# A change to a kernel

A Trainium2 kernel in raw Bass. Each change is traced through the code before it is run; then its result is given, and at the end why.

## The inputs

From the reference program:

~~~python
D_MODEL = 1024
BATCH = 1
SEQ = 1024
DEPTH = 2
DEC_BATCH = 1
DEC_SEQ = 32
PAST_LEN = 512
CHUNK = 64
CONV_W = 4
A_HEADS = 8
A_DK = 128
A_DV = 128
A_QK = A_HEADS * A_DK
A_VW = A_HEADS * A_DV
A_CONV_CH = 2 * A_QK + A_VW
B_HEADS = 16
B_HD = 64
B_W = B_HEADS * B_HD
BAND_CHUNKS = 8
BAND_ROWS = BAND_CHUNKS * CHUNK
MAX_REL = 128
C_HEADS = 8
C_DK = 128
C_DV = 256
C_QK = C_HEADS * C_DK
C_VW = C_HEADS * C_DV
GATE_RANK = 16
GATE_TAU = 16.0
GLA_BLOCK = 16
MEM_LEN = 256
M_HEADS = 4
M_HD = 128
M_W = M_HEADS * M_HD
EPS = 1e-6
L0_SPLITS = (A_CONV_CH, A_HEADS, A_HEADS, A_VW, B_W, B_W, B_W, B_W)
L1_SPLITS = (C_QK, C_QK, C_VW, GATE_RANK, C_VW)
L0_IN = sum(L0_SPLITS)
L1_IN = sum(L1_SPLITS)
kernel_name = 'hybrid_streaming_encoder_step'
~~~

The reference program's inputs, by name, type and shape:

~~~text
x_prompt: float32 [1, 1024, 1024]
x_sample: float32 [1, 32, 1024]
mem_prompt: float32 [1, 256, 1024]
state_l0_gdn_conv: float32 [1, 3, 3072]
state_l0_gdn: float32 [1, 8, 128, 128]
cache_l0_band_k: float32 [1, 512, 16, 64]
cache_l0_band_v: float32 [1, 512, 16, 64]
cache_l0_mem_k: float32 [1, 256, 4, 128]
cache_l0_mem_v: float32 [1, 256, 4, 128]
state_l1_gla: float32 [1, 8, 128, 256]
cache_l1_mem_k: float32 [1, 256, 4, 128]
cache_l1_mem_v: float32 [1, 256, 4, 128]
l0_norm_g: float32 [1024]
l0_w_in: float32 [1024, 8208]
l0_conv_w: float32 [4, 3072]
l0_a_log: float32 [8]
l0_dt_bias: float32 [8]
l0_a_onorm_g: float32 [128]
l0_b_q_g: float32 [64]
l0_b_k_g: float32 [64]
l0_b_rel_bias: float32 [16, 257]
l0_w_out: float32 [2048, 1024]
l0_mnorm_g: float32 [1024]
l0_mem_norm_g: float32 [1024]
l0_w_mkv: float32 [1024, 1024]
l0_mk_g: float32 [128]
l0_w_mq: float32 [1024, 1024]
l0_mq_g: float32 [128]
l0_w_mo: float32 [512, 1024]
l1_norm_g: float32 [1024]
l1_w_in: float32 [1024, 6160]
l1_w_gate_up: float32 [16, 1024]
l1_gate_bias: float32 [1024]
l1_c_onorm_g: float32 [256]
l1_w_out: float32 [2048, 1024]
l1_mnorm_g: float32 [1024]
l1_mem_norm_g: float32 [1024]
l1_w_mkv: float32 [1024, 1024]
l1_mk_g: float32 [128]
l1_w_mq: float32 [1024, 1024]
l1_mq_g: float32 [128]
l1_w_mo: float32 [512, 1024]
~~~

## The kernel

This version passes the check below. Parts that the changes do not touch are left out, as marked.

~~~python
import math
from contextlib import ExitStack
import concourse.bass as bass
from concourse import mybir
F32 = mybir.dt.float32
ACT = mybir.ActivationFunctionType
ALU = mybir.AluOpType
AX = mybir.AxisListType
ds = bass.ds
D = 1024
KD = D // 128
NP, NS = 1024, 32
NTOK = NP + NS
TILES = 9
PAD = TILES * 128
CHUNK = 64
# ... lines 17 to 22 left out
NEG = -1e30
# ... lines 24 to 38 left out
def load_ahead(sp, loads):
    for buf, src, loaded in loads:
        sp.dma_start(buf, src).then_inc(loaded, 16)
# ... lines 42 to 56 left out
def turn_input(nc, ident, ones, eps, x_in, xT, gain, hT, ahead):
    with ExitStack() as ctx:
        def sb(n, shape):
            return ctx.enter_context(nc.sbuf_tensor("turn_" + n, shape, F32))
# ... lines 61 to 76 left out
        with nc.Block() as block:
# ... lines 78 to 108 left out
            def _(act):
                act.dma_start(g[:, :], gain.rearrange("(k p) -> p k", p=128), allow_slow_non_contiguous=True).then_inc(g_ld, 16)
                act.preload_act_table_set("natural_log_exp_and_others")
                def turned(t):
# ... lines 113 to 115 left out
                    act.activation(xT[:, :, cols(t)], TX[:, t % 2, :, 0:rows(t)], ACT.Copy).then_inc(x_act, 1)
                act.wait_ge(consts, 1)
                for t in range(TILES):
# ... lines 119 to 125 left out
                    act.activation(rs[0:r, t:t + 1], rs[0:r, t:t + 1], ACT.Exp, scale=-0.5).then_inc(rs_ok, 1)
# ... lines 127 to 130 left out
            def _(pool):
                pool.memset(ident[:, :], 0.0).then_inc(cleared, 1)
# ... lines 133 to 157 left out
H_A = 8
GC = 384
LEVELS = 6
# ... lines 161 to 165 left out
def gdn(nc, ident, ones, eps, hT, W, w_ld, w_in, conv_w, conv_state, a_log, dt_bias, onorm_g, state_in,
        gate_rows, o_dram, conv_p, conv_s, state_p, state_s, mem, mem_layers, mem_T, xT, xT_dram, OF, S3, ahead):
    with ExitStack() as ctx:
        def sb(name, shape):
            return ctx.enter_context(nc.sbuf_tensor("gdn_" + name, shape, F32))
# ... lines 171 to 175 left out
        causal = sb("causal", [128, 128])
        level = sb("level", [128, LEVELS, 128])
# ... lines 178 to 181 left out
        U = sb("U", [128, 3, 3 + NP + 3 + CHUNK])
        zraw = sb("zraw", [128, NTOK])
        conv = sb("conv", [128, 3, NP + 3 + CHUNK])
        act3 = sb("act3", [128, 3, PAD])
        zs = xT[:, 7, 0:NTOK]
        GB = sb("GB", [128, PAD])
        EG = sb("EG", [128, PAD])
        dec = xT[:, 0, :].rearrange("p (t n) -> p t n", n=128)
# ... lines 190 to 195 stand in the diff
        KR = xT[:, 4, :].rearrange("p (t n) -> p t n", n=128)
        KE = xT[:, 5, :].rearrange("p (t n) -> p t n", n=128)
        KZ = sb("KZ", [128, 2, TILES, 128])
# ... lines 199 to 202 left out
        tap = sb("tap", [128, NP + 3 + CHUNK])
        cwv = sb("cwv", [128, 7])
        Ub = sb("Ub", [128, 2, 128])
        S, Sn = S3[:, 0:2, :], S3[:, 2, :]
# ... lines 207 to 210 left out
        gn = sb("gn", [128, TILES])
        kss, qss, kin, rk, cc, negc, epsq = (sb(n, [128, TILES]) for n in ("kss", "qss", "kin", "rk", "cc", "negc", "epsq"))
# ... lines 213 to 216 left out
        P3 = ctx.enter_context(nc.psum_tensor("gdn_P3", [128, 3, 512], F32))
        X3 = ctx.enter_context(nc.psum_tensor("gdn_X3", [128, 3, 512], F32))
# ... lines 219 to 236 left out
        p_step, tok_done, st_g, x_st, o_padded = sem("p_step"), sem("tok_done"), sem("st_g"), sem("x_st"), sem("o_padded")
# ... lines 238 to 241 left out
        gb_ld = sem("gb_ld")
# ... lines 243 to 248 left out
        next_g, diffs, dec_ok = sem("next_g"), sem("diffs"), sem("dec_ok")
        kk_done, qk_done, at_ok, qk_ok = sem("kk_done"), sem("qk_done"), sem("at_ok"), sem("qk_ok")
        masked, tt_ok, tm_ok = sem("masked"), sem("tt_ok"), sem("tm_ok")
        v_done, v_out, x_done = sem("v_done"), sem("v_out"), sem("x_done")
# ... lines 253 to 263 left out
        FILL_NEXT = {"turn": 8, "k": 4, "q": 4, "qk": 3, "v": 3, "level": 3, "chain": 2, "ws": 2, "su": 1}
        FILL_LAST = {"turn": 4, "k": 4, "q": 4, "qk": 3, "v": 3, "level": 2, "chain": 2, "ws": 2, "su": 0}
        PROJ_ENDS = [8 * (m + 1) for m in range(12)]
        MEM_ENDS = [16 * x + 12 + 4 * m for x in range(4) for m in range(2)]
        def places(fill):
            def steps_at(place, n=0):
# ... lines 270 to 274 left out
                if place == "level":
                    return at + fill["level"] * n
                at += fill["level"] * LAST + fill["chain"]
                return at + (fill["ws"] + fill["su"]) * n
# ... lines 279 to 284 stand in the diff
            return col[:, 3 * g:3 * g + 3].unsqueeze(2).broadcast_to([128, 3, 128])
        def chunk(c):
            t, a = (c // 2, c % 2)
            return t, a, slice(64 * a, 64 * a + 64), slice(64 - 64 * a, 128 - 64 * a)
# ... lines 289 to 294 stand in the diff
                def load_w(n, j, col):
# ... lines 296 to 301 stand in the diff
                    sp.dma_start(state_s[ds(h, 1), :, :].rearrange("o d v -> d (o v)"), Sn[:, :]).then_inc(st_s, 16)
                def store_tails(h):
                    sp.wait_ge(tail_out, h + 1)
                    for j in (1, 2, 0):
                        col = h * 128 + 1024 * j
                        sp.dma_start(conv_p[:, ds(col, 128)], tailsT[3 * j:3 * j + 3, :]).then_inc(st_tail, 16)
                        sp.dma_start(conv_s[:, ds(col, 128)], tailsT[9 + 3 * j:12 + 3 * j, :]).then_inc(st_tail, 16)
                def store_out(h):
                    sp.wait_ge(o_fin, h * 3 + 3)
                    sp.dma_start(o_dram[ds(h * 128, 128), 0:NP], OF[:, 0:NP]).then_inc(st_o, 16)
                    sp.dma_start(o_dram[ds(h * 128, 128), NP:NTOK], OF[:, NP:NTOK]).then_inc(st_o, 16)
# ... lines 313 to 329 left out
                sp.dma_start(alog[:, :], a_log.unsqueeze(1)).then_inc(ld_small, 16)
                sp.dma_start(dtb[:, :], dt_bias.unsqueeze(1)).then_inc(ld_small, 16)
                sp.dma_start(onorm[:, :], onorm_g.unsqueeze(1)).then_inc(ld_small, 16)
# ... lines 333 to 339 left out
                for k in range(KD):
                    sp.dma_start(xT_dram[128 * k:128 * k + 128, :], xT[:, k, 0:NTOK]).then_inc(x_st, 16)
                sp.dma_start(sall[:, :, :], state_in.rearrange("h d v -> d h v")).then_inc(ld_state, 16)
                next_w(0, 0)
                next_w(0, 1)
                sp.wait_ge(d_step, 5)
# ... lines 346 to 351 stand in the diff
                for l in range(2):
                    for m in range(2):
                        sp.dma_start(mem_T[l].rearrange("(k p) t -> p k t", p=128)[:, :, 128 * m:128 * m + 128],
# ... lines 355 to 358 left out
                with sp.Fori(1, H_A - 1) as h:
# ... lines 360 to 401 left out
            def _(pe):
# ... lines 403 to 440 left out
                def head(h, more, before):
# ... lines 442 to 454 left out
                    for g in range(3):
                        for t in range(3):
                            c = 384 * g + 128 * t
                            mm = pe.transpose(X3[:, g, 128 * t:128 * t + 128], act3[:, 1, c:c + 128], ident[:, :])
                        mm.then_inc(k_turn, 1)
                    wait(pe, o_add, h * TILES)
                    for g in range(3):
# ... lines 462 to 470 stand in the diff
                    for g in range(3):
                        pe.wait_ge(k_rows, h * 3 + g + 1)
                        for t in range(3):
                            c = 384 * g + 128 * t
                            mm = pe.transpose(X3[:, g, 128 * t:128 * t + 128], act3[:, 0, c:c + 128], ident[:, :])
                        mm.then_inc(q_turn, 1)
                    fill(FILL["qk"])
                    for g in range(3):
                        pe.wait_ge(q_sq, h * 3 + g + 1)
                        for t in range(3):
                            c = 384 * g + 128 * t
                            mm = pe.matmul(X3[:, g, 128 * t:128 * t + 128], act3[:, 1, c:c + 128], act3[:, 0, c:c + 128],
# ... lines 483 to 486 left out
                    for g in range(3):
                        pe.wait_ge(qk_ok, h * 3 + g + 1)
                        for t in range(3):
                            c = 384 * g + 128 * t
                            mm = pe.transpose(X3[:, g, 128 * t:128 * t + 128], act3[:, 2, c:c + 128], ident[:, :])
                        mm.then_inc(v_turn, 1)
                    pe.wait_ge(tails_ok, h * 2 + 2)
                    pe.transpose(X3[0:18, 2, GC:GC + 128], tails[:, :], ident[:, :]).then_inc(v_turn, 1)
                    for l in range(1, LEVELS):
                        for g in range(3):
# ... lines 497 to 504 stand in the diff
                            pe.wait_ge(v_out, h * 15 + 3 * (l - 1) + g + 1)
                            if l == 1:
                                pe.wait_ge(vb_ok, h * 3 + g + 1)
# ... lines 508 to 515 stand in the diff
                    for g in range(3):
                        pe.wait_ge(tt_ok, h * 18 + 3 * LAST + g + 1)
                        for t in range(3 * g, 3 * g + 3):
                            mm = pe.matmul(P3[:, g, 128 * (t - 3 * g):128 * (t - 3 * g) + 128], KE[:, t, :], TT[:, t, :],
                                           start=True, stop=True)
                        mm.then_inc(w_done, 1)
                        for t in range(3 * g, 3 * g + 3):
                            mm = pe.matmul(X3[:, g, 128 * (t - 3 * g):128 * (t - 3 * g) + 128], TT[:, t, :], VB[:, t, :],
# ... lines 524 to 529 left out
                    for c in range(N):
                        t, a, P, _ = chunk(c)
# ... lines 532 to 548 left out
                        pe.matmul(X3[:, 2, 0:128], KZ[:, a, t, :], Ub[:, t % 2, :], start=True, stop=True).then_inc(su_done, 1)
                        if ends_tile(c):
# ... lines 551 to 554 left out
                            pe.matmul(P3[:, t % 2, 0:128], QK[:, t, :], Ub[:, t % 2, :], start=True, stop=True).then_inc(o_done, 1)
# ... lines 556 to 591 left out
                for q, (row, p0) in enumerate(((G, 0), (beta, 32), (eg, 0), (egl, 0))):
                    for t in range(TILES):
                        c = (q * TILES + t) * H_A
                        bank = pb if p0 else px
                        mm = pe.transpose(bank[:, c:c + H_A], row[:, 128 * t:128 * t + 128], ident[p0:p0 + H_A, p0:p0 + H_A])
                mm.then_inc(tok_done, 1)
                first_tile(8)
# ... lines 599 to 605 stand in the diff
            @block.scalar
            def _(act):
                def proj_copy(n, m):
# ... lines 609 to 613 left out
                    else:
# ... lines 615 to 620 left out
                        if c0 + w > NP:
                            w = NP - c0
                            act.activation(dst[:, 0:w], pj[:, m % 2, 0:w], ACT.Copy)
                            dst = U[:, j, 6 + NP:6 + NTOK]
                            act.activation(dst, pj[:, m % 2, w:w + NS], ACT.Copy).then_inc(proj_out, 1)
                            return
                    act.activation(dst, pj[:, m % 2, 0:w], ACT.Copy).then_inc(proj_out, 1)
                def mem_copy(i):
# ... lines 629 to 632 left out
                        act.wait_ge(tails_ok, H_A * 2)
                    else:
                        act.wait_ge(mk_st[m], 16 * x)
# ... lines 636 to 642 stand in the diff
                    FILL = FILL_NEXT if more else FILL_LAST
                    steps_at = places(FILL)
                    def jobs(steps):
# ... lines 646 to 650 left out
                    def silu_of(j, sem, value):
                        act.wait_ge(sem, value)
                        act.activation(act3[:, j, 0:NP], conv[:, j, 0:NP], ACT.Silu).then_inc(silu, 1)
                        act.activation(act3[:, j, NP:CW], conv[:, j, NP + 3:], ACT.Silu).then_inc(silu, 1)
# ... lines 655 to 676 left out
                    for g in range(3):
                        act.wait_ge(q_turn, h * 3 + g + 1)
                        for t in range(3):
                            s = act.activation(VV[:, 3 * g + t, :], X3[:, g, 128 * t:128 * t + 128], ACT.Square,
                                               accum_out=qss[:, 3 * g + t:3 * g + t + 1])
                        s.then_inc(q_sq, 1)
                    act.preload_act_table_set("natural_log_exp_and_others")
                    wait(act, vb_ok, h * 3)
# ... lines 685 to 691 stand in the diff
                    for l in range(1, LEVELS):
                        for g in range(3):
# ... lines 694 to 700 stand in the diff
                        act.activation(WQ[:, 3 * g:3 * g + 3, 0:4:3, :],
                                       P3[:, g, 0:GC].rearrange("p (t s n) -> p t s n", t=3, s=2), ACT.Copy).then_inc(w_out, 1)
                    jobs(steps_at("chain", 0))
                    act.wait_ge(q_sq, h * 3 + 3)
                    for c in range(N):
                        t, a, P, X = chunk(c)
                        act.wait_ge(ws_done, h * N + c + 1)
                        act.activation(OI[P, t, :], X3[X, c % 2, 0:128], ACT.Copy).then_inc(inter_ok, 1)
                        jobs(steps_at("chain", c + 1) - FILL["su"])
                        if c % 2 == 0 and c:
                            u = t - 1
                            act.wait_ge(o_add, h * TILES + u + 1)
                            act.activation(VV[:, u, :], OI[:, u, :], ACT.Square, accum_out=oss[:, u:u + 1]).then_inc(o_sq, 1)
                        if c in (8, 14):
# ... lines 715 to 718 left out
                            act.activation(rs[:, 3 * g:3 * g + 3], rs[:, 3 * g:3 * g + 3], ACT.Exp, scale=-0.5).then_inc(o_rs, 1)
# ... lines 720 to 728 left out
                    act.activation(rs[:, 6:9], rs[:, 6:9], ACT.Exp, scale=-0.5).then_inc(o_rs, 1)
# ... lines 730 to 734 left out
                act.activation(alog[:, :], alog[:, :], ACT.Exp).then_inc(a_step, 1)
# ... lines 736 to 742 left out
                act.activation(e[:, 0:NTOK], e[:, 0:NTOK], ACT.Exp, scale=-1.0).then_inc(a_step, 1)
# ... lines 744 to 746 left out
                act.activation(b[:, 0:NTOK], ab[32:32 + H_A, 0:NTOK], ACT.Exp, scale=-1.0).then_inc(a_step, 1)
# ... lines 748 to 751 left out
                act.activation(beta[:, 0:NTOK], b[:, 0:NTOK], ACT.Exp, scale=-1.0).then_inc(a_step, 1)
                proj_copy(0, 4)
                act.wait_ge(ld_mem, 64)
                act.wait_ge(x_st, KD * 16)
# ... lines 756 to 761 left out
                act.activation(mss[:, 1, :], mss[:, 1, :], ACT.Exp, scale=-0.5).then_inc(m_rs, 1)
                proj_copy(0, 5)
                act.wait_ge(m_rs, 1)
                for m in range(2):
                    act.activation(M[m], M[m], ACT.Copy, scale=mss[:, 1, m:m + 1]).then_inc(m_scaled, 1)
                proj_copy(0, 6)
                act.wait_ge(d_step, 5)
                act.activation(eg, G, ACT.Exp).then_inc(a_step, 1)
                proj_copy(0, 7)
                act.wait_ge(d_step, 6)
                act.activation(egl, egl, ACT.Exp).then_inc(a_step, 1)
# ... lines 773 to 779 left out
                with act.Fori(1, H_A - 1) as h:
# ... lines 781 to 783 left out
            def _(dve):
                def next_gates(n):
                    wait(dve, diffs, n * TILES)
                    dve.tensor_copy(gn[:, :], tok[:, ds(n, 1), 0, :].rearrange("p o t -> p (o t)")).then_inc(next_g, 1)
# ... lines 788 to 795 stand in the diff
                    dve.wait_ge(o_turn, h * 3 + g + 1)
                    dve.wait_ge(silu_z, h + 1)
                    if g == 0:
                        wait(dve, st_o, h * 32)
                    dve.scalar_tensor_tensor(OF[:, c0:c0 + w], P3[:, 2, 0:w], onorm[:, 0:1], zs[:, c0:c0 + w],
                                             ALU.mult, ALU.mult).then_inc(o_fin, 1)
                def head(h, more, before):
                    wait(dve, params, h * 5)
                    dve.tensor_copy(cwc[:, :, :], taps[:, :, :].rearrange("p (j h) s -> p h j s", j=3)[:, ds(h, 1), :, :]
                                    .rearrange("p o j s -> p (o j) s")).then_inc(params, 1)
                    wait(dve, kz_ok, h * 6)
                    dve.tensor_copy(cur[:, :, :], tok[:, ds(h, 1), 1:3, :].rearrange("p o q t -> p (o q) t")).then_inc(params, 1)
                    for a in range(2):
                        P = slice(64 * a, 64 * a + 64)
                        dve.tensor_copy(cz[P, a, :], tok[P, ds(h, 1), 3, :].rearrange("p o t -> p (o t)")).then_inc(params, 1)
# ... lines 811 to 838 left out
                    dve.tensor_tensor(cc[:, :], cur[:, 0, :], kin[:, :], ALU.mult).then_inc(k_coef, 1)
                    dve.wait_ge(k_coef, h * 4 + 3)
                    wait(dve, masked, h * 18)
                    for g in range(3):
# ... lines 843 to 864 stand in the diff
                        dve.tensor_tensor(g3(VB, g), p3(X3, g), by_token(rk, g), ALU.mult).then_inc(vb_ok, 1)
                    wait(dve, st_tail, h * 96)
                    dve.tensor_copy(tailsT[:, :], X3[0:18, 2, GC:GC + 128]).then_inc(tail_out, 1)
# ... lines 868 to 877 stand in the diff
                    dve.wait_ge(q_eps, h * 2 + 1)
                    dve.tensor_scalar(epsq[:, :], epsq[:, :], EPS * 128.0, None, ALU.mult).then_inc(q_eps, 1)
                    for g in range(3):
                        dve.wait_ge(u0_done, h * 3 + g + 1)
                        dve.tensor_tensor(g3(CU, g), p3(X3, g), by_token(cc, g), ALU.mult).then_inc(cu_ok, 1)
# ... lines 883 to 894 left out
                    for c in range(N):
                        t, a, P, _ = chunk(c)
# ... lines 897 to 914 left out
                        if ends_tile(c):
                            dve.wait_ge(o_done, h * TILES + t + 1)
                            dve.wait_ge(inter_ok, h * N + c + 1)
                            dve.tensor_tensor(OI[:, t, :], OI[:, t, :], P3[:, t % 2, 0:128], ALU.add).then_inc(o_add, 1)
# ... lines 919 to 943 left out
                step(dve.tensor_tensor(egl[:, :].rearrange("p (c n) -> p c n", n=CHUNK), last,
                                       G[:, :].rearrange("p (c n) -> p c n", n=CHUNK), ALU.subtract))
                dve.wait_ge(x_st, KD * 16)
# ... lines 947 to 949 left out
                for m in range(2):
                    for r in range(2):
                        dve.wait_ge(m_turn, 2 * m + r + 1)
                        for l in range(2):
                            dve.tensor_tensor(mT[l][m][:, 4 * r:4 * r + 4, :], X3[:, 2 - r, :].rearrange("p (k n) -> p k n", k=4),
                                              mg[:, l, 4 * r:4 * r + 4].unsqueeze(2).broadcast_to([128, 4, 128]),
                                              ALU.mult).then_inc(m_ok, 1)
                dve.wait_ge(tok_done, 1)
                places_of = tok[:, :, :, :].rearrange("p h q t -> p q t h")
                by_place = [bank[:, 0:4 * TILES * H_A].rearrange("p (q t h) -> p q t h", q=4, t=TILES) for bank in (px, pb)]
# ... lines 960 to 965 stand in the diff
                    difference(0, t)
                head(0, True, False)
                with dve.Fori(1, H_A - 1) as h:
# ... lines 969 to 972 left out
            def _(pool):
# ... lines 974 to 977 left out
                pool.memset(fresh[:, :].rearrange("p (c n) -> p c n", n=CHUNK)[:, :, 0:1], 0.0).then_inc(cleared, 1)
                pool.memset(GB[:, CW:PAD], 0.0)
                pool.memset(act3[:, :, CW:PAD], 0.0)
                pool.memset(U[:, :, 0:3], 0.0)
                pool.memset(U[:, :, NP + 6 + NS:], 0.0).then_inc(padded, 1)
                pool.memset(causal[:, :], 0.0).then_inc(p_step, 1)
                pool.memset(level[:, :, :], 0.0).then_inc(p_step, 1)
                pool.wait_ge(p_step, 2)
                pool.affine_select(out=causal[:, :], in_=causal[:, :], compare_op=ALU.is_ge, fill=NEG, base=0,
                                   pattern=[[1, 128]], channel_multiplier=-1).then_inc(p_step, 1)
                for l in range(LEVELS):
# ... lines 989 to 995 stand in the diff
                    pool.affine_select(out=v, in_=v, compare_op=ALU.is_ge, fill=0.0, base=0,
                                       pattern=[[-2 * s, nb], [0, s]], channel_multiplier=1).then_inc(p_step, 1)
# ... lines 998 to 1003 stand in the diff
                def taps_v(n):
                    wait(pool, v_taps, n * 2)
                    wait(pool, conv_v, n * 7)
                    pool.tensor_copy(cwv[:, :], taps[:, 16:24, :][:, ds(n, 1), :].rearrange("p o s -> p (o s)")).then_inc(v_taps, 1)
                    pool.wait_ge(v_taps, n * 2 + 1)
                    pool.tensor_tensor(U[:, 2, NP + 3:NP + 6], cwv[:, 4:7], ones[:, 0:3], ALU.mult).then_inc(v_taps, 1)
                def conv_values(n, steps):
                    w = NP + 3 + CHUNK
                    for i in steps:
# ... lines 1013 to 1019 left out
                        if i == 0 or i % 2:
                            dst = tap if i else conv[:, 2, :]
                            pool.tensor_tensor(dst[:, 0:w], U[:, 2, k:k + w], cwv[:, k:k + 1].broadcast_to([128, w]),
# ... lines 1023 to 1025 left out
                def head(h, more, before):
                    wait(pool, ws_done, h * N)
                    wait(pool, s_ok, h * N)
                    pool.tensor_copy(Ss[:, :], sall[:, ds(h, 1), :].rearrange("p o n -> p (o n)")).then_inc(ss_ok, 1)
                    if before:
                        scale_out(h - 1, 2)
                    pool.wait_ge(params, h * 5 + 4)
# ... lines 1033 to 1043 stand in the diff
                                pool.tensor_tensor(WQ[:, 3 * g:3 * g + 3, 1:3, :].rearrange("p t s n -> p t (s n)"),
# ... lines 1045 to 1062 stand in the diff
                    scale_out(h, 0)
                    if more:
                        conv_values(h + 1, range(3, 7))
                    scale_out(h, 1)
# ... lines 1067 to 1073 stand in the diff
                pool.wait_ge(m_st, 64)
                head(0, True, False)
                with pool.Fori(1, H_A - 1) as h:
# ... lines 1077 to 1082 left out
BAND = 9 * CHUNK
# ... lines 1084 to 1089 left out
def band(nc, ident, ones, eps, hT, W, w_ld, w_in, q_g, k_g, rel_bias, cache_k, cache_v, bias_rows,
# ... lines 1091 to 1093 left out
    with ExitStack() as ctx:
        def sb(n, shape):
            return ctx.enter_context(nc.sbuf_tensor("band_" + n, shape, F32))
# ... lines 1097 to 1130 left out
        for at, w in ((768, 384), (768 + 384 * (H_A - 1), 288)):
# ... lines 1132 to 1146 left out
        eo_ld, x_ld, x_st = [[sem("eo_ld0"), sem("eo_ld0b")], [sem("eo_ld1")], [sem("eo_ld2")]], [sem("x_ld0"), sem("x_ld1")], [sem("x_st0"), sem("x_st1")]
# ... lines 1148 to 1204 left out
        def by_halves(buf, u, at=0):
            w = halves(u)
            return buf[:, at:at + keys(u)].rearrange("p (b n) -> p b n", b=len(w))
        with nc.Block() as block:
            @block.sync
            def _(sp):
                def load_w(n, j):
                    sp.dma_start(W[:, BAND_SLOT[j], :, :], w_cols[:, :, ds(n * 128 + COL[j], 128)]).then_inc(w_ld[j], 16)
                def load_keys(n):
                    sp.dma_start(ckr[:, :, :], cache_k.rearrange("(m p) d -> p m d", p=128)[:, :, ds(n * 128, 128)]).then_inc(ck_ld, 16)
                def load_values(n, p):
                    sp.dma_start(VC[p][:, :, :], cache_v.rearrange("(m p) d -> p m d", p=128)[:, :, ds(n * 128, 128)]).then_inc(vc_ld, 16)
# ... lines 1217 to 1256 left out
                def pair(n, p, more, values):
# ... lines 1258 to 1262 left out
                    sp.dma_start(o_dram[ds(n * 128 + 1024, 128), :], OF[:, :]).then_inc(st_o, 16)
# ... lines 1264 to 1267 left out
                for x, g in enumerate((q_g, k_g)):
                    for e in range(2):
                        sp.dma_start(g2[64 * e:64 * e + 64, x:x + 1], g.unsqueeze(1)).then_inc(g_ld, 16)
# ... lines 1271 to 1295 left out
                sp.wait_ge(x_st[0], 6 * 16)
                sp.wait_ge(x_st[1], 6 * 16)
# ... lines 1298 to 1431 left out
            def _(act):
# ... lines 1433 to 1447 left out
                def take(n, p, m):
# ... lines 1449 to 1451 left out
                    if kind in FAST:
# ... lines 1453 to 1459 left out
                        act.activation(fast_place(target(p, x), UNITS_OF[u], kind), src[:, 0:fast_width(UNITS_OF[u], kind)],
                                       ACT.Copy).then_inc(act_out, 1)
# ... lines 1462 to 1479 left out
                    elif kind == "ko":
                        wait(act, st_k, n * 32)
                        act.activation(KO[0:NS, 4, :], src[0:NS, 0:128], ACT.Copy).then_inc(act_out, 1)
                    elif kind == "ck":
                        wait(act, s_done, (n - 1) * UNITS)
                        act.activation(CK[p][:, :], src, ACT.Copy).then_inc(act_out, 1)
                    else:
# ... lines 1487 to 1490 left out
                        act.activation(VT[p][:, t0:t1, :], src[:, 0:128 * (t1 - t0)].rearrange("p (t n) -> p t n", n=128),
                                       ACT.Copy).then_inc(act_out, 1)
# ... lines 1493 to 1500 left out
                def sigmoid(n, p, step):
# ... lines 1502 to 1508 left out
                    if step == 1:
                        act.activation(s, s, ACT.Exp, scale=-1.0).then_inc(z_act, 1)
                    elif step == 2:
                        act.activation(s, s, ACT.Ln, bias=1.0).then_inc(z_act, 1)
                    else:
                        act.wait_ge(z_log, n + 1)
                        act.activation(s, s, ACT.Exp).then_inc(z_act, 1)
                def pair(n, p, more):
# ... lines 1517 to 1530 left out
                    def copy_turned(u):
# ... lines 1532 to 1537 left out
                        act.activation(ET[:, u % 2, 0:w], PT[:, 0:w], ACT.Copy).then_inc(et_a, 1)
# ... lines 1539 to 1564 left out
            def _(dve):
# ... lines 1566 to 1598 left out
                def normalise(n, p, s, h):
# ... lines 1600 to 1603 left out
                    if s == 4:
                        for e in range(2):
                            P = slice(64 * e, 64 * e + 64)
# ... lines 1607 to 1612 left out
                    else:
                        for e in range(2):
                            P, c0 = slice(64 * e, 64 * e + 64), SPLIT * h + 256 * u
# ... lines 1616 to 1628 left out
                def pair(n, p, more, again=True):
# ... lines 1630 to 1666 left out
                    def gate(u):
# ... lines 1668 to 1676 left out
                        for e in range(2):
                            P = slice(64 * e, 64 * e + 64)
# ... lines 1679 to 1780 left out
SPLIT = 512
# ... lines 1782 to 1798 left out
        mm = pe.matmul(bank[:, 0:w], left(name, k), right(name, k, unit[0], w),
                       start=name in ("P1", "P5", "P2") and k == 0, stop=k == FAST_K - 1, skip_group_check=True)
# ... lines 1801 to 1814 left out
        elif name in ("P6", "P3", "P7"):
# ... lines 1816 to 1879 left out
def gla(nc, ident, ones, eps, hT, W, w_ld, w_in, w_up, gate_bias, onorm_g, state_in, o_dram, state_p, state_s,
# ... lines 1881 to 1883 left out
    with ExitStack() as ctx:
        def sb(n, shape):
            return ctx.enter_context(nc.sbuf_tensor("gla_" + n, shape, F32))
# ... lines 1887 to 1890 left out
        seen = sb("seen", [128, 128])
# ... lines 1892 to 1910 left out
        AT = sb("AT", [128, TILES, 128])
        CB = AT[:, :, :].rearrange("p t n -> p (t n)")[:, 0:CW]
        KT = sb("KT", [128, TILES, 128])
        S = sb("S", [128, 2, DV_C])
# ... lines 1915 to 1925 left out
        X = ctx.enter_context(nc.psum_tensor("gla_X", [128, 3, 512], F32))
# ... lines 1927 to 1934 left out
        eo_ld, x_ld, x_st = [[sem("eo_ld0"), sem("eo_ld0b")], [sem("eo_ld1")], [sem("eo_ld2")]], [sem("x_ld0"), sem("x_ld1")], [sem("x_st0"), sem("x_st1")]
# ... lines 1936 to 1943 left out
        at_done, at_ok, kt_done, kt_ok = sem("at_done"), sem("at_ok"), sem("kt_done"), sem("kt_ok")
# ... lines 1945 to 1954 left out
        ROUNDS = [(PP, (0, 1)), (X[:, 2, :], (2, 3)), (O[:, 0, :], (4, 5)), (O[:, 1, :], (6, 7)), (PP, (8,))]
# ... lines 1956 to 1991 left out
        with nc.Block() as block:
# ... lines 1993 to 2066 left out
            def _(pe):
# ... lines 2068 to 2098 left out
                def turn_values(h, r):
                    bank, tiles = ROUNDS[r]
# ... lines 2101 to 2220 left out
            def _(act):
# ... lines 2222 to 2231 left out
                def values_out(h, r):
                    bank, tiles = ROUNDS[r]
# ... lines 2234 to 2512 left out
def early_o(sp, o_dram, o_early, o_ld, c, k0=0, k1=8):
# ... lines 2514 to 2557 left out
def finish_layer(nc, l, ident, ones, eps, hT, Wb, late_ld, rest_ld, w_out, w_mq, w_mo, mnorm_g, mq_g, o_dram,
# ... lines 2559 to 2561 left out
    with ExitStack() as ctx:
        def sb(n, shape):
            return ctx.enter_context(nc.sbuf_tensor(f"fin{l}_{n}", shape, F32))
        sem = semaphores(nc, ctx, f"fin{l}_")
        xT = sb("xT", [128, KD, NTOK])
        R = sb("R", [128, KT_ * NTOK])
# ... lines 2568 to 2580 left out
        ps = ctx.enter_context(nc.psum_tensor(f"fin{l}_ps", [128, 8, 512], F32))
# ... lines 2582 to 2659 left out
        with nc.Block() as block:
# ... lines 2661 to 2717 left out
            def _(pe):
# ... lines 2719 to 2748 left out
                for b, (n, r) in enumerate(BLOCKS):
# ... lines 2750 to 2760 left out
                    for u, unit_ in enumerate(UNITS_OF):
                        for name in FAST:
# ... lines 2763 to 2768 left out
                            bank = ps[:, step % 2, :]
# ... lines 2770 to 3293 left out
def hybrid_streaming_encoder_step(nc, x_prompt, x_sample, mem_prompt, state_l0_gdn_conv, state_l0_gdn,
# ... lines 3295 to 3306 left out
    gate_rows = scratch("gate_rows", [H_A, PAD])
# ... lines 3308 to 3313 left out
    with ExitStack() as ctx:
        ident = ctx.enter_context(nc.sbuf_tensor("ident", [128, 128], F32))
# ... lines 3316 to 3325 left out
        with nc.sbuf_tensor("o_last", [128, PAD], F32) as o_last, nc.sbuf_tensor("S3", [128, 3, 128], F32) as S3:
            with nc.sbuf_tensor("x_kept", [128, KD, PAD], F32) as x_kept:
# ... lines 3328 to 3365 left out
    outs = [nc.dram_tensor(f"out_{i}_dram", shape, _mybir.dt.from_np(_np.dtype("float32")), kind="ExternalOutput").ap()
            for i, shape in enumerate(_OUTS)]
# ... lines 3368 to 3370 left out
~~~

## The check

Each version is built for the chip and then run in the instruction-level simulator with its race detector on. The run must end, and the outputs must be finite and agree with the reference within bounds. A version can fail by a data race, a semaphore race, a deadlock, NaN or inf, wrong values, a read of memory that it has not written, or a refusal by the build. The simulator fills memory that was never written with NaN and refuses most reads of bytes that still belong to an earlier tile.

## Change 1, to the kernel above

~~~diff
--- before.py
+++ after.py
@@ -190,6 +190,9 @@
         AT = sb("AT", [128, TILES, 128])
         QK = sb("QK", [128, TILES, 128])
         TT = sb("TT", [128, TILES, 128])
+        TI = AT[:, :, CHUNK:128]
+        GO = dec[:, :, CHUNK:128]
+        eyes = sb("eyes", [128, CHUNK])
         TM = xT[:, 1, :].rearrange("p (t n) -> p t n", n=128)
         BT = xT[:, 2, :].rearrange("p (t n) -> p t n", n=128)
         VV = xT[:, 3, :].rearrange("p (t n) -> p t n", n=128)
@@ -279,6 +282,10 @@
             return steps_at
         def g3(buf, g):
             return buf[:, 3 * g:3 * g + 3, :]
+        def own(buf, g):
+            return buf[:, 3 * g:3 * g + 3, 0:CHUNK]
+        def p3_own(bank, g):
+            return bank[:, g, 0:3 * CHUNK].rearrange("p (t n) -> p t n", t=3)
         def p3(bank, g):
             return bank[:, g, 0:GC].rearrange("p (t n) -> p t n", t=3)
         def by_token(col, g):
@@ -289,6 +296,7 @@
         def ends_tile(c):
             return c % 2 == 1 or c == N - 1
         TURN_AT = {10: 0, 16: 1}
+        HALVES = (slice(0, CHUNK), slice(CHUNK, 2 * CHUNK))
         with nc.Block() as block:
             @block.sync
             def _(sp):
@@ -296,6 +304,9 @@
                     sp.dma_start(W[:, j, :, :], w_cols[:, :, ds(col, 128)]).then_inc(w_ld[j], 16)
                 def load_gates(n):
                     sp.dma_start(GB[:, 0:CW], gate_rows[ds(n, 1), 0:CW].to_broadcast([128, CW])).then_inc(gb_ld, 16)
+                    for a, P in enumerate(HALVES):
+                        chunks = gate_rows[ds(n, 1), :].rearrange("o (t a i) -> o t a i", a=2, i=CHUNK)[:, :, a, :]
+                        sp.dma_start(GO[P, :, :], chunks.to_broadcast([CHUNK, TILES, CHUNK])).then_inc(gb_ld, 16)
                 def store_state(h):
                     sp.wait_ge(s_ok, h * N + N)
                     sp.dma_start(state_p[ds(h, 1), :, :].rearrange("o d v -> d (o v)"), S[:, 0, :]).then_inc(st_p, 16)
@@ -346,6 +357,7 @@
                 sp.dma_start(gate_rows, G).then_inc(st_g, 16)
                 sp.wait_ge(st_g, 16)
                 sp.wait_ge(padded, 1)
+                sp.wait_ge(x_st, KD * 16)
                 load_gates(0)
                 next_w(0, 2)
                 sp.wait_ge(m_ok, 8)
@@ -462,9 +474,9 @@
                         if g == 2:
                             wait(pe, o_fin, h * 3)
                         for t in range(3):
-                            c = 384 * g + 128 * t
-                            mm = pe.matmul(P3[:, g, 128 * t:128 * t + 128], act3[:, 1, c:c + 128], act3[:, 1, c:c + 128],
-                                           start=True, stop=True)
+                            for a, P in enumerate(HALVES):
+                                k = act3[:, 1, 384 * g + 128 * t + 64 * a:384 * g + 128 * t + 64 * a + 64]
+                                mm = pe.matmul(P3[P, g, 64 * t:64 * t + 64], k, k, start=True, stop=True)
                         mm.then_inc(kk_done, 1)
                     fill(FILL["q"])
                     pe.wait_ge(silu, h * 6 + 4)
@@ -497,8 +509,9 @@
                             pe.wait_ge(masked, h * 18 + 3 * l + g + 1)
                             pe.wait_ge(tm_ok, h * 15 + 3 * (l - 1) + g + 1)
                             for t in range(3):
-                                mm = pe.matmul(P3[:, g, 128 * t:128 * t + 128], BT[:, 3 * g + t, :], TM[:, 3 * g + t, :],
-                                               start=True, stop=True)
+                                for P in HALVES:
+                                    mm = pe.matmul(P3[P, g, 64 * t:64 * t + 64], BT[P, 3 * g + t, 0:64], TM[P, 3 * g + t, 0:64],
+                                                   start=True, stop=True)
                             mm.then_inc(v_done, 1)
                         fill(1)
                         for g in range(3):
@@ -508,8 +521,9 @@
                                 if g == 2:
                                     pe.wait_ge(tail_out, h + 1)
                             for t in range(3):
-                                mm = pe.matmul(X3[:, g, 128 * t:128 * t + 128], VV[:, 3 * g + t, :], TT[:, 3 * g + t, :],
-                                               start=True, stop=True)
+                                for P in HALVES:
+                                    mm = pe.matmul(X3[P, g, 64 * t:64 * t + 64], VV[P, 3 * g + t, 0:64], TI[P, 3 * g + t, :],
+                                                   start=True, stop=True)
                             mm.then_inc(x_done, 1)
                         fill(FILL["level"] - 1)
                     pe.wait_ge(ke_ok, h * 3 + 3)
@@ -599,7 +613,7 @@
                 pe.wait_ge(padded, 1)
                 pe.wait_ge(o_padded, 1)
                 head(0, True, False)
-                with pe.Fori(1, H_A - 1) as h:
+                for h in range(1, H_A - 1):
                     head(h, True, True)
                 head(H_A - 1, False, True)
                 turn_out(H_A - 1, 2)
@@ -636,7 +650,7 @@
                     act.activation(mem_out[m], pj[:, m, :], ACT.Copy).then_inc(mk_out, 1)
                 def gates(n, g):
                     act.wait_ge(diffs, n * TILES + 3 * g + 3)
-                    act.activation(g3(dec, g), g3(dec, g), ACT.Exp).then_inc(dec_ok, 1)
+                    act.activation(own(dec, g), own(dec, g), ACT.Exp).then_inc(dec_ok, 1)
                 def head(h, more, before):
                     ends = PROJ_ENDS if more else MEM_ENDS
                     left = list(range(len(ends)))
@@ -685,7 +699,7 @@
                     act.activation(rk[:, :], kss[:, :], ACT.Ln, bias=eps[:, 0:1]).then_inc(rk_ok, 1)
                     act.wait_ge(rk_ok, h * 2 + 1)
                     act.activation(rk[:, :], rk[:, :], ACT.Exp, scale=0.5).then_inc(rk_ok, 1)
-                    act.wait_ge(gb_ld, h * 16 + 16)
+                    act.wait_ge(gb_ld, h * 48 + 48)
                     act.activation(EG[:, :], GB[:, :], ACT.Exp).then_inc(eg_ok, 1)
                     jobs(steps_at("v"))
                     act.wait_ge(q_sq, h * 3 + 3)
@@ -694,7 +708,7 @@
                             act.wait_ge(v_done, h * 15 + 3 * (l - 1) + g + 1)
                             if l > 1:
                                 act.wait_ge(x_done, h * 15 + 3 * (l - 2) + g + 1)
-                            act.activation(g3(VV, g), p3(P3, g), ACT.Copy).then_inc(v_out, 1)
+                            act.activation(own(VV, g), p3_own(P3, g), ACT.Copy).then_inc(v_out, 1)
                         jobs(steps_at("level", l))
                     for g in range(3):
                         act.wait_ge(w_done, h * 3 + g + 1)
@@ -788,8 +802,8 @@
                 def difference(n, t):
                     if t == 0:
                         dve.wait_ge(next_g, n + 1)
-                        dve.wait_ge(gb_ld, n * 16 + 16)
-                    dve.scalar_tensor_tensor(dec[:, t, :], GB[:, 128 * t:128 * t + 128], gn[:, t:t + 1], causal[:, :],
+                        dve.wait_ge(gb_ld, n * 48 + 48)
+                    dve.scalar_tensor_tensor(dec[:, t, 0:64], GO[:, t, :], gn[:, t:t + 1], causal[:, 0:64],
                                              ALU.subtract, ALU.add).then_inc(diffs, 1)
                 def finish(h, g):
                     c0, w = 384 * g, 384 if g < 2 else NTOK - 768
@@ -843,22 +857,24 @@
                         dve.wait_ge(kk_done, h * 3 + g + 1)
                         dve.wait_ge(dec_ok, h * 3 + g + 1)
                         for t in range(3 * g, 3 * g + 3):
-                            s = dve.scalar_tensor_tensor(AT[:, t, :], P3[:, g, 128 * (t - 3 * g):128 * (t - 3 * g) + 128],
-                                                         cc[:, t:t + 1], dec[:, t, :], ALU.mult, ALU.mult)
+                            s = dve.scalar_tensor_tensor(AT[:, t, 0:64], P3[:, g, 64 * (t - 3 * g):64 * (t - 3 * g) + 64],
+                                                         cc[:, t:t + 1], dec[:, t, 0:64], ALU.mult, ALU.mult)
                         s.then_inc(at_ok, 1)
                     dve.tensor_scalar(negc[:, :], cc[:, :], -1.0, None, ALU.mult).then_inc(k_coef, 1)
-                    eye = ident[:, :].unsqueeze(1).broadcast_to([128, 3, 128])
+                    eye = eyes[:, :].unsqueeze(1).broadcast_to([128, 3, 64])
                     wait(dve, u0_done, h * 3)
                     wait(dve, o_done, h * TILES)
                     for g in range(3):
                         dve.wait_ge(qk_done, h * 3 + g + 1)
-                        dve.tensor_tensor(g3(QK, g), p3(X3, g), g3(dec, g), ALU.mult).then_inc(qk_ok, 1)
+                        for P in HALVES:
+                            mm = dve.tensor_tensor(g3(QK, g)[P, :, P], p3(X3, g)[P, :, P], own(dec, g)[P, :, :], ALU.mult)
+                        mm.then_inc(qk_ok, 1)
                     for g in range(3):
                         dve.wait_ge(masked, h * 18 + g + 1)
-                        dve.tensor_tensor(g3(TT, g), eye, g3(BT, g), ALU.subtract).then_inc(tt_ok, 1)
+                        dve.tensor_tensor(g3(TI, g), eye, own(BT, g), ALU.subtract).then_inc(tt_ok, 1)
                     for g in range(3):
                         dve.wait_ge(tt_ok, h * 18 + g + 1)
-                        dve.transpose(g3(TM, g), g3(TT, g)).then_inc(tm_ok, 1)
+                        dve.transpose(own(TM, g), g3(TI, g)).then_inc(tm_ok, 1)
                     dve.wait_ge(rk_ok, h * 2 + 2)
                     for g in range(3):
                         dve.wait_ge(v_turn, h * 4 + (g + 1 if g < 2 else 4))
@@ -868,10 +884,14 @@
                     for l in range(1, LEVELS):
                         for g in range(3):
                             dve.wait_ge(x_done, h * 15 + 3 * (l - 1) + g + 1)
-                            dve.tensor_tensor(g3(TT, g), g3(TT, g), p3(X3, g), ALU.subtract).then_inc(tt_ok, 1)
                             if l < LAST:
+                                dve.tensor_tensor(g3(TI, g), g3(TI, g), p3_own(X3, g), ALU.subtract).then_inc(tt_ok, 1)
                                 dve.wait_ge(tt_ok, h * 18 + 3 * l + g + 1)
-                                dve.transpose(g3(TM, g), g3(TT, g)).then_inc(tm_ok, 1)
+                                dve.transpose(own(TM, g), g3(TI, g)).then_inc(tm_ok, 1)
+                            else:
+                                for P in HALVES:
+                                    mm = dve.tensor_tensor(g3(TT, g)[P, :, P], g3(TI, g)[P, :, :], p3_own(X3, g)[P, :, :], ALU.subtract)
+                                mm.then_inc(tt_ok, 1)
                     dve.wait_ge(q_sq, h * 3 + 3)
                     wait(dve, ms_ok, h * 3)
                     dve.tensor_scalar(epsq[:, :], qss[:, :], EPS, None, ALU.add).then_inc(q_eps, 1)
@@ -960,6 +980,8 @@
                 dve.tensor_copy(places_of[:, 0, :, :], by_place[0][:, 0, :, :])
                 dve.tensor_copy(places_of[:, 2:4, :, :], by_place[0][:, 2:4, :, :])
                 step(dve.tensor_copy(places_of[:, 1, :, :], by_place[1][:, 1, :, :]))
+                dve.memset(QK[:, :, :], 0.0)
+                dve.memset(TT[:, :, :], 0.0)
                 dve.wait_ge(p_step, 4 + LEVELS)
                 next_gates(0)
                 for t in range(TILES):
@@ -989,7 +1011,7 @@
                     v = level[:, l, :].rearrange("p (b u r) -> p b u r", u=2, r=1 << l)[:, :, 1, :]
                     pool.memset(v, 1.0).then_inc(p_step, 1)
                 pool.wait_ge(p_step, 3 + LEVELS)
-                pool.memset(causal[0:CHUNK, CHUNK:128], NEG).then_inc(p_step, 1)
+                pool.tensor_copy(causal[CHUNK:128, 0:CHUNK], causal[CHUNK:128, CHUNK:128]).then_inc(p_step, 1)
                 for l in range(LEVELS):
                     s, nb = 1 << l, 64 >> l
                     v = level[:, l, :].rearrange("p (b u r) -> p b u r", u=2, r=s)[:, :, 1, :]
@@ -998,6 +1020,10 @@
                     pool.wait_ge(p_step, 5 + LEVELS + 2 * l)
                     pool.affine_select(out=v, in_=v, compare_op=ALU.is_ge, fill=0.0, base=s - 1,
                                        pattern=[[2 * s, nb], [0, s]], channel_multiplier=-1).then_inc(p_step, 1)
+                pool.wait_ge(p_step, 4 + 3 * LEVELS)
+                pool.tensor_copy(level[CHUNK:128, :, 0:CHUNK], level[CHUNK:128, :, CHUNK:128]).then_inc(p_step, 1)
+                for P in HALVES:
+                    pool.tensor_copy(eyes[P, :], ident[P, P]).then_inc(p_step, 1)
                 def scale_out(h, g):
                     pool.wait_ge(o_rs, h * 3 + g + 1)
                     pool.tensor_tensor(g3(OI, g), g3(OI, g), by_token(rs, g), ALU.mult).then_inc(o_scaled, 1)
@@ -1033,11 +1059,19 @@
                     wait(pool, w_done, h * 3)
                     wait(pool, su_done, h * N)
                     for l in range(LEVELS):
-                        if l == 0:
+                        mask = level[:, l, 0:CHUNK].unsqueeze(1).broadcast_to([128, 3, CHUNK])
+                        for g in range(3):
+                            pool.wait_ge(at_ok, h * 3 + g + 1)
+                            if l == 1:
+                                pool.wait_ge(tt_ok, h * 18 + g + 1)
+                            elif l > 1:
+                                pool.wait_ge(v_done, h * 15 + 3 * (l - 2) + g + 1)
+                            pool.tensor_tensor(own(BT, g), own(AT, g), mask, ALU.mult).then_inc(masked, 1)
+                        if l == 1:
                             for g in range(3):
                                 pool.wait_ge(k_rows, h * 3 + g + 1)
                                 pool.tensor_tensor(g3(KE, g), g3(KR, g), by_token(cur[:, 1, :], g), ALU.mult).then_inc(ke_ok, 1)
-                        elif l == 3:
+                        elif l == 2:
                             pool.wait_ge(eg_ok, h + 1)
                             pool.wait_ge(silu, h * 6 + 4)
                             for g in range(3):
@@ -1045,18 +1079,10 @@
                                                    act3[:, 0, 384 * g:384 * g + 384].rearrange("p (t n) -> p t n", t=3),
                                                    EG[:, 384 * g:384 * g + 384].rearrange("p (t n) -> p t n", t=3),
                                                    ALU.mult).then_inc(qg_ok, 1)
-                        elif l >= 4:
-                            a = l - 4
+                        elif l in (3, 4):
+                            a = l - 3
                             for g in range(3):
                                 pool.tensor_tensor(g3(KZ[:, a, :, :], g), g3(KR, g), by_token(cz[:, a, :], g), ALU.mult).then_inc(kz_ok, 1)
-                        mask = level[:, l, :].unsqueeze(1).broadcast_to([128, 3, 128])
-                        for g in range(3):
-                            pool.wait_ge(at_ok, h * 3 + g + 1)
-                            if l == 1:
-                                pool.wait_ge(tt_ok, h * 18 + g + 1)
-                            elif l > 1:
-                                pool.wait_ge(v_done, h * 15 + 3 * (l - 2) + g + 1)
-                            pool.tensor_tensor(g3(BT, g), g3(AT, g), mask, ALU.mult).then_inc(masked, 1)
                     if more:
                         taps_v(h + 1)
                         conv_values(h + 1, range(3))
@@ -1067,7 +1093,7 @@
                 pool.wait_ge(d_step, 1)
                 taps_v(0)
                 conv_values(0, range(7))
-                pool.wait_ge(p_step, 4 + 3 * LEVELS)
+                pool.wait_ge(p_step, 7 + 3 * LEVELS)
                 pool.wait_ge(ld_state, 16)
                 pool.wait_ge(tok_done, 1)
                 pool.wait_ge(st_g, 16)
~~~

### Trace

1. The hunks, in order.
- New views `TI = AT[:, :, 64:128]` and `GO = dec[:, :, 64:128]` (inside `xT[:, 0]`); new SBUF tensor `eyes` [128, 64].
- Helpers `own` (columns 0:64 of three tiles), `p3_own` (PSUM columns 0:192), `HALVES`.
- `load_gates`: two more DMAs into `GO`, on `gb_ld`; `x_st` wait before `load_gates(0)`.
- K·K matmuls: 64×64 halves into `P3[P, g, 64t:64t+64]`.
- Level matmuls: operands `BT[P]`, `TM[P]` into `P3[P]`; `VV[P]`, `TI[P]` into `X3[P]`.
- PE `Fori` becomes a Python loop.
- ACT: `gates` and the `VV` copy narrowed; `gb_ld` wait `h*48+48`.
- DVE: `difference` reads `GO`; `AT`, `QK`, `TI`, `TM`, `TT` rewritten; memsets of `QK` and `TT`.
- Pool: `causal` memset becomes a copy; `level` and `eyes` copies; `p_step` wait `7+3*LEVELS`; mask block moved ahead of `KE`, `WQ`, `KZ`.

2. `gb_ld`. Three DMAs of 16 give 48 per head: head 0 waits 48, head 1 waits 96, head 7 waits 384. Both printed waiters match. Shapes: PAD = 1152 = 9×2×64, so `chunks` is [1, 9, 64], broadcast to [64, 9, 64], equal to `GO[P]`. `gate_rows` is written whole from `G` under `st_g`.

3. `GO` for head 0. The store to `xT_dram` reads `xT[:, 0]`; the new `sp.wait_ge(x_st, KD * 16)` = 128 puts the load behind it. For later heads the old `GO` is read by `difference` only, as `GB` was; the wait in front of `load_gates(n)` is left out.

4. `p_step` by hand, LEVELS = 6. Memsets give 2, the `causal` select 3, six `level` memsets 9. After `wait_ge(p_step, 9)` the `causal` copy gives 10, which DVE awaits as `4 + LEVELS`. Twelve selects give 22 = `4 + 3*LEVELS`. The `level` copy and two `eyes` copies give 25 = `7 + 3*LEVELS`. Counts agree. Each copy keeps its partitions, and source columns 64:128 are disjoint from destination 0:64.

5. `eyes` before its first read. DVE reads it after `dve.wait_ge(masked, h * 18 + g + 1)`. Pool increments `masked` only inside `head`, behind its wait for 25. Ordered.

6. Values. The select keeps column ≥ partition; rows 64:128, columns 64:128 copied to 0:64 give the same triangle per chunk. `dec[p, t, 0:64]` is gate(i) − gate(p) within the chunk of p. `QK` and `TT` receive only diagonal blocks, with zeros elsewhere from the memsets. The levels with s ≤ 32 stay inside a chunk. `dve.transpose` works on 32×32 blocks; [128, 3, 64] holds whole blocks, each on its own quadrant, the same blocks as the old diagonal. `tt_ok` still counts 3 + 5×3 = 18 per head.

7. The memsets of `QK` and `TT` carry no `then_inc`. Are the zeros ordered before the reads? PE reads `QK` and `TT` behind `qk_ok` and `tt_ok`, incremented by later DVE instructions. Between lie `next_gates(0)`, whose `next_g` increment DVE itself awaits in `difference(0, 0)`, and many further waits. The Trainium skill, "PSUM — Partial Sum Buffer", states that the VectorE queue is strict FIFO and that an increment on an engine instruction fires at completion. The diagonal rewrite of `QK` in head 0 therefore comes after a self-wait on a younger instruction. This closes on `dve.wait_ge(next_g, n + 1)`.

8. `TI` across heads. The last write of head h is at l = 4; readers are DVE's transpose at l = 4, PE at l = 5 and DVE at l = 5. Head h+1 writes `TI` on DVE after `x_done` waits of head h, and after a wait on `masked`. Pool reads `own(AT)`, columns 0:64, disjoint from `TI`. `TT` of head h is read by the `w_done` and `u0_done` matmuls; DVE passes `wait(dve, u0_done, h * 3)` before the next write. Closed.

9. Pool reorder. Masks for l = 0 wait `at_ok`; l = 1 waits `tt_ok` of level 0; `KE` follows at l = 1 behind `k_rows`. At l = 2 masks wait `v_done` of level 1, then `eg_ok` and `silu`. ACT increments `eg_ok` before its level loop, so no cycle forms. `cz` and `cur` stay behind `pool.wait_ge(params, h * 5 + 4)`. `masked` is still 18 and `kz_ok` 6 per head. `WQ` and `KZ` are now written earlier, but `su_done` at `h * N` precedes the loop.

10. K·K halves. `k` = `act3[:, 1, ...]` spans partitions 0:128, M = 64. Outputs start at partition 0 or 64 of bank g: two column tiles, one row range. Different column tiles may share a bank on disjoint partitions. Each is `start=True, stop=True` on fresh columns, so cleared bits lose no sum. Legal.

11. Level matmuls. For l = 1, g = 0, t = 0 the first reads `BT[0:64, 0, 0:64]`, `TM[0:64, 0, 0:64]` and writes `P3[0:64, 0, 0:64]`. The second reads `BT[64:128, 0, 0:64]` and writes `P3[64:128, 0, 0:64]`. The Trainium skill, "TensorE: Matmul & The Clock Gate", takes the row position from the operands' start partition and says matmuls in distinct row groups run concurrently. These are tiles (0, 0) and (64, 64): two row tiles. `P3` is [128, 3, 512] fp32, so `P3[:, 0]` is one 2 KiB bank for both.

12. Is there a wait between them? The loop reads `for t in range(3): for P in HALVES: mm = pe.matmul(...)`, then one `mm.then_inc(v_done, 1)`. Six matmuls alternate row tile 0, 64, 0, 64, 0, 64 into bank g with no wait and no increment between. The `X3` group repeats this with `VV[P]` and `TI[P]`, at every level and head.

13. The rule. The Trainium skill, "PSUM — Partial Sum Buffer", cites the vendor's guide: different row tiles cannot access one bank at the same time, and software must synchronise them. The same page records the measured collision for one bank × quadrant, and clean runs across quadrants for two different engines. Here the halves write quadrants 0–1 and 2–3, so the measured case is not met exactly. The row-tile rule as worded names the bank and makes its exception for column tiles only. By that wording the pair is an unsynchronised same-bank write. Before the change these operands spanned all 128 partitions, so the pair is new.

14. The unrolled PE loop replaces register values of h by constants 1 to 6; counts are unchanged. `eyes` adds 256 bytes per partition; the total cannot be formed.

15. Weighing. Counts, first writes and values close. One open item remains, from steps 11 to 13: two row tiles write one PSUM bank back to back, first at head 0, level 1, `P3[:, 0]`, on every schedule. The disjoint quadrants leave a real chance that this is tolerated and the version passes. The forecast is a PSUM bank conflict at that pair.

Verdict before the run: it fails with a data race (chance of passing: 45 in 100).

### Result

The version failed with a data race.

~~~text
RaceCondition: Serialization hazard (Pool instruction with Q7 core 0 reading SBUF partitions 64-79 then Pool instruction with Q7 core 4 reading SBUF partitions 64-79): the earlier instruction is Pool instruction #25 and engine Pool is only synchronized with Pool instructions through #24 when the current instruction issues; two Q7 cores both reading, or both writing, the same 16 SBUF partitions at the same time can corrupt data and hang the Pool engine (seen on trn2 hardware). Make the Pool engine wait for the earlier instruction's completion before it issues the current one.
Earlier instruction:
I-7676 :  PL TensorCopy wait:S[gdn_p_step]>=9 out=[dt.float32@gdn_causal_set+8192:[[128, 64], [1, 64]]] in=[dt.float32@gdn_causal_set+8256:[[128, 64], [1, 64]]]  update:S[gdn_p_step]++1
Current instruction:
I-7677 :  PL TensorScalarAffineSelect out=[dt.float32@gdn_level_set+1:[[768, 128], [2, 64]]] in=[R[Pool_zero], dt.float32@gdn_level_set+1:[[768, 128], [2, 64]]] base=0 pattern=[[-2, 64], [0, 1]] channel_multiplier=1 compare_op=AluOpType.is_ge fill_value=nan  update:S[gdn_p_step]++1
~~~

## Trying a fix

The message sets Pool instruction #25, the `causal` copy, against I-7677, the first `affine_select` on `level`; Pool is synchronised only through #24. Q7 cores are counted from the operand's start partition. The copy starts at partition 64, so core 0 reads 64-79; the select starts at 0, so core 4 reads 64-79. The replaced memset started at 0, where the cores agreed. Step 4 counted `p_step` but not cores. A repair can wait for the copy, the tenth increment, before the selects: `4 + LEVELS`. The same slip follows the `level` and `eyes` copies: both reach partitions 64-127 from start 64, and full-height `taps_v(0)` comes before the wait for `7 + 3 * LEVELS`. That wait is needed right after them. Among themselves these copies give no partition two cores.

~~~diff
--- before.py
+++ after.py
@@ -1013,4 +1013,5 @@
                 pool.wait_ge(p_step, 3 + LEVELS)
                 pool.tensor_copy(causal[CHUNK:128, 0:CHUNK], causal[CHUNK:128, CHUNK:128]).then_inc(p_step, 1)
+                pool.wait_ge(p_step, 4 + LEVELS)
                 for l in range(LEVELS):
                     s, nb = 1 << l, 64 >> l
@@ -1025,4 +1026,5 @@
                 for P in HALVES:
                     pool.tensor_copy(eyes[P, :], ident[P, P]).then_inc(p_step, 1)
+                pool.wait_ge(p_step, 7 + 3 * LEVELS)
                 def scale_out(h, g):
                     pool.wait_ge(o_rs, h * 3 + g + 1)
~~~

Both waits ask for counts Pool itself has already issued, 10 and 25, so neither can deadlock, and no semaphore total or allocation changes. Every switch between start partition 64 and start partition 0 at the printed setup lines is then separated where the partitions meet. The main risk is a second fault hidden by this early one: the two row tiles in one PSUM bank, or the left-out wait before the later `GO` loads. Passing is somewhat more likely than not. Chance of passing: 62 in 100.

The patched version passed the check.

The run confirms the two waits together; the reported pair tests only the first, so the second is argued from the printed lines, and the patched version was not run on a chip. Whether the second was needed also rests on left-out lines: `pool.wait_ge(d_step, 1)` stands before `taps_v(0)`, and the DVE lines that first raise `d_step` are not printed. Of the two `eyes` copies only the second starts at partition 64. The patch cures the fault and keeps the whole change. It gives up the overlap across each wait, so that `taps_v(0)` now starts behind all three late copies. The later wait for `7 + 3 * LEVELS` is redundant.

## Why change 1 failed

The deciding rule, stated by the message, is that two Q7 cores must not both read, or both write, the same 16 partitions at once, even in different tensors. The Trainium skill, "GPSIMD Engine Reference", agrees that consecutive Pool instructions are no barrier. Before the change no wait protected these lines, only the equal start partition. The message reports corruption and hangs seen on trn2.

The trace in hindsight. The forecast was right by a wrong cause. Steps 11 to 13 and 15 blamed two row tiles in `P3[:, 0]`. The patched version keeps those matmuls, so the checker accepts them; that settles nothing about the chip.

Step 4 counted correctly (10, 22, 25) but closed on "Each copy keeps its partitions" without comparing the cores of the copy with those of the select that follows it.

Step 15, "One open item remains", is false: the Pool pair was open.

Step 9, "`WQ` and `KZ` are now written earlier", is false: after the masks of l = 2 is the old place before those of l = 3, and likewise for `KZ`; only `KE` moved, later.

Step 3, read by `difference` only, "as `GB` was", is false of `GB`: ACT also reads it, in `act.activation(EG[:, :], GB[:, :], ACT.Exp)`.

Steps 2 (shape of `G`), 3 and 8 (`LAST`) rested on left-out lines.

To carry over. When a change gives a Pool instruction another start partition, or adds one, check the Pool instructions before and after it. If one reads, or writes, through a different Q7 core the same partitions that this one reads, or writes, look for a completion wait between them, even when the tensors differ. Here the starts were 64 and 0.
